# A change to a kernel

A Trainium2 kernel in raw Bass. Each change is traced through the code before it is run; then its result is given, and at the end why.

## The inputs

From the reference program:

~~~python
D_MODEL = 1024
BATCH = 1
SEQ = 256
DEPTH = 1
D_MIX = 2 * D_MODEL
ATTN_WIDTH = D_MIX // 2
SB_HEAD_DIM = 64
SB_HEADS = ATTN_WIDTH // SB_HEAD_DIM
SB_BLOCK = 128
SSD_WIDTH = D_MIX - ATTN_WIDTH
SSD_HEAD_DIM = 64
SSD_HEADS = SSD_WIDTH // SSD_HEAD_DIM
SSD_GROUPS = 2
SSD_STATE = 128
SSD_CONV_K = 4
SSD_CHUNK = 128
SSD_CONV_CH = SSD_WIDTH + 2 * SSD_GROUPS * SSD_STATE
IN_SPLITS = (ATTN_WIDTH, ATTN_WIDTH, ATTN_WIDTH, SSD_WIDTH, SSD_WIDTH,
             SSD_GROUPS * SSD_STATE, SSD_GROUPS * SSD_STATE, SSD_HEADS)
D_IN = sum(IN_SPLITS)
MEM_LEN = 256
XA_HEADS = 4
XA_HEAD_DIM = D_MODEL // XA_HEADS
D_FF = 2816
EPS = 1e-6
ATTN_HEADS = 8
ATTN_KV_HEADS = 2
ATTN_GROUP = ATTN_HEADS // ATTN_KV_HEADS
ATTN_HEAD_DIM = 64
ATTN_WIDTH_2 = ATTN_HEADS * ATTN_HEAD_DIM
KV_WIDTH = ATTN_KV_HEADS * ATTN_HEAD_DIM
WINDOW = 128
ATTN_BLOCK = 128
HGRN_HEADS = 4
HGRN_DK = 128
HGRN_DV = 128
HGRN_WIDTH = HGRN_HEADS * HGRN_DK
HGRN_V_WIDTH = HGRN_HEADS * HGRN_DV
def setup_inputs(seed=0):
    out = dict(first_inputs(seed))
    for name, value in second_inputs(seed + 1).items():
        if name != "x":
            out[name + "_2"] = value
    return out
def setup_inputs(seed=0):
    import zlib
    import numpy as np
    out = dict(_drawn_inputs(seed))
    spreads = {}
    factors = {'ffn1_pre_g': 2.783,
     'ffn1_post_g': 3.715,
     'conv_b': 3.043,
     'ssd_norm_g': 3.923,
     'attn_norm_g': 4.078,
     'mix_post_g': 3.105,
     'xa_pre_g': 3.593,
     'xa_post_g': 3.559,
     'ffn2_pre_g': 4.792,
     'ffn2_post_g': 16.88,
     'norm_mix_g_2': 5.718,
     'attn_sinks_2': 109.515,
     'hgrn_lb_logits_2': 8.0,
     'hgrn_norm_g_2': 8.0,
     'norm_ffn_g_2': 31.904,
     'norm_final_g_2': 23.091}
    for name, (base, spread) in spreads.items():
        noise = np.random.default_rng([zlib.crc32(name.encode()), seed]).standard_normal(out[name].shape)
        drawn = base * np.exp(spread * noise) if base else spread * noise
        out[name] = __import__('jax').numpy.asarray(drawn.astype(out[name].dtype))
    for name, factor in factors.items():
        out[name] = (out[name] * factor).astype(out[name].dtype)
    return out
~~~

## The kernel

This version passes the check below. Parts that the changes do not touch are left out, as marked.

~~~python
import collections
import math
from contextlib import ExitStack
import concourse.bass as bass
from concourse import mybir
F32 = mybir.dt.float32
U32 = mybir.dt.uint32
I32 = mybir.dt.int32
F32R = mybir.dt.float32r
ALU = mybir.AluOpType
ACT = mybir.ActivationFunctionType
AX = mybir.AxisListType
# ... lines 13 to 16 left out
NRAW = 4
# ... lines 18 to 29 left out
        self.engine, self.own, self.n, self.met, self.named = engine, own, 0, {}, {}
    def wait_ge(self, sem, value):
        if self.met.get(sem, 0) < value:
            self.met[sem] = value
            self.engine.wait_ge(sem, value)
    def mark(self, name=""):
        self.n += 1
        self.named.setdefault(name, []).append(self.n)
        return 1
# ... lines 39 to 96 left out
def body(nc, ctx, A, out):
    S = Signals(nc, ctx)
# ... lines 99 to 114 left out
    AR = sb("AR", [P, 14604])
# ... lines 116 to 126 left out
    XH, XL = XX[:, :, 0, :], XX[:, :, 1, :]
# ... lines 128 to 158 left out
    ROWS = ("ffn1_post_g", "mix_post_g", "xa_post_g", "ffn2_post_g", "norm_ffn_g_2", "norm_final_g_2")
# ... lines 160 to 189 left out
    Mb = [ar(2048 + 512 * i, 4, P) for i in range(2)]
    xw, st = JA[:, :], ar(1024, D)
    Lb = [ar(3072 + 512 * i, 4, P) for i in range(2)]
    Gb = [ar(12298 + 512 * i, 4, P) for i in range(2)]
    tmp = ar(13834, 512)
    qTm = ar(8192, 8, 256)
    Sx = [ar(10240 + 1024 * i, 4, 256) for i in range(2)]
    pT = ar(12288, 8, 256)
    oT = catB
    bias = ar(10752, 8, 256)
    di = AR[:, 12800:13056].bitcast(I32)
    df, ng = ar(13056, 256), ar(13312, 256)
    aq, ak, av = ar(0, 4, 256), ar(1024, 256), ar(1280, 2, 128)
    hq, kn, lf, hv, hg = ar(1536, 4, 256), ar(2560, 2, 512), ar(3584, 2, 512), ar(4608, 2, 512), ar(5632, 4, 256)
    eb, kinv, kd, aT = ar(6656, 4, 256), ar(7680, 4, 256), ar(8704, 2, 512), ar(9728, 2, 4, P)
    ga, gh = ar(10752, 8, 256), ar(2560, 8, 256)
    ST = ar(12800, 2, 4, P)
    S0, S1 = ar(6656, 8, 128), ar(7680, 8, 256)
    pT2 = ar(9728, 8, 3, P)
    ya, yh = (YY[:, 0:4, :], YY[:, 4:8, :]), (YY[:, 8:12, :], YY[:, 12:16, :])
    rb = [kinv[:, 2 * jp:2 * jp + 2, :] for jp in range(2)]
    mt = [ar(8704 + 512 * i, 2, 256) for i in range(2)]
    keys, qp = heads(XN[:, :, :].rearrange("p a b -> p (a b)"), 16), ar(1024, 4, 256)
    xn2 = (JA[:, :], ar(0, D))
    SC = [ar(8192 - 2048 * i, 16, P) for i in range(2)]
    def head_rows(i):
        return slice(14 - 2 * i, 16 - 2 * i)
    at = [10240]
    def a2(*shape):
        at[0] += math.prod(shape)
        return ar(at[0] - math.prod(shape), *shape)
    def a2u(n):
        at[0] += n
        return AU[:, at[0] - n:at[0]]
    iot = a2(16)
    ioti = a2u(16).bitcast(I32)
    un = [dict(V=a2(2, 16), I=a2u(32), IF=a2(2, 16), best=a2(16), pos=a2u(16), pp=a2u(32), pf=a2(2, 16),
               sel=a2(2, 16), idx=a2u(16), e=a2(16), s=a2(1), r=a2(1), nb=a2(1), a=a2(16), g=a2(16), w=a2(16))
          for _ in range(3)]
    cand = [a2(256), a2(256)]
    oh = a2(2, 16, 16)
    diag = [a2(P) for _ in range(8)]
    spots = [GS[:, i, :] for i in range(12)]
    AFTER_OUT = len(spots)
    spots += [a2(D), LB[:, :, :].rearrange("p a b -> p (a b)"), ar(5120, D)]
    OVER_W3 = (len(spots) - 1,)
    EARLY = len(spots)
    assert at[0] <= 14604
    SCALES = {"ffn1": 0, "mix": 1, "ffn2": 2, "mix2": 3}
    NORM = {n: i for i, n in enumerate(("ffn1_pre", "ffn1_post", "mix_pre", "mem", "ssd", "ssd1", "mix_post", "xa_pre",
                                        "xa_post", "ffn2_pre", "ffn2_post", "mix2_pre", "peer", "final"))}
    PRE = {"xa": 0}
    POST = {"ffn1": 0, "mix": 1, "xa": 2, "ffn2": 3}
    TURN = {"ffn1": 0, "mix": 1, "mem": 2, "xa": 3, "ffn2": 4, "mix2": 5, "peer": 6}
    ACC = {"ffn1": 0, "w_out": 11, "wo": 19, "ffn2": 23}
    ACC_END = {"ffn1": 11, "mix": 19, "xa": 23, "ffn2": 34}
    MEM = first["mem"]
    PQ = first["peer_q"]
    NSPLIT = PQ - 1
    def load_of(k):
        return k if k < MEM else k + 1
    WBUF = [(WH[:, i, :], WL[:, i, :]) for i in range(NCONV)]
    WBUF += [tuple(YY[:, a:a + 8, :].rearrange("p a b -> p (a b)") for a in (b, b + 8)) for b in (16, 0)]
    W2 = [first["w_out_2"] - 1] + [first["w_out_2_rest"] - 1 + i for i in range(3)]
    WBUF += [(W3[:, 0:2048], W3[:, 2048:4096])]
    buf_of = {W2[0]: 2, W2[3]: 3, W2[1]: 4}
    in_turn = [k for k in range(NSPLIT) if k not in buf_of]
    buf_of.update({k: i % NCONV for i, k in enumerate(in_turn)})
    def before_in_buf(k):
        return next((j for j in range(k - 1, -1, -1) if buf_of[j] == buf_of[k]), None)
    QW = [RAW[:, (PQ + i) % NRAW, :] for i in range(4)]
    QW += [GS[:, a + 2 * buf_of[k]:a + 2 * buf_of[k] + 2, :].rearrange("p a n -> p (a n)")
           for k in in_turn[-2:] for a in (12, 16)]
    spots += [v[:, D * r:D * r + D] for v in QW[:4] for r in range(2)]
    DVE_HI = range(first["w_in"] + 13, first["w_in"] + 19)
    gone = {}
    at_bank = {}
    LAG = 8
    SCHEDULE = [("query", 0), ("tile", (2, 0)), ("tile", (2, 1)), ("items", range(0, 6)), ("evict", 2), ("tile", (3, 0)),
                ("scores", 2), ("items", range(6, 8)), ("keep", 2), ("tile", (3, 1)), ("items", range(8, 10)), ("evict", 3),
                ("items", range(10, 11)), ("scores", 3), ("items", range(11, 13)), ("keep", 3)]
    j = 13
    for i in range(4, 8):
        t = 15 + 11 * (i - 4)
        SCHEDULE += [("items", range(j, t)), ("tile", (i, 0)), ("items", range(t, t + 2)), ("tile", (i, 1)),
                     ("items", range(t + 2, t + 4)), ("evict", i), ("items", range(t + 4, t + 5)), ("scores", i),
                     ("items", range(t + 5, t + 7)), ("keep", i)]
        j = t + 7
    SCHEDULE += [("items", range(j, 256 + LAG))]
    OPEN = {s: (0, ("out1", 3 if s in (4, 5, 6, 7) else 4 if s < AFTER_OUT else 2 if s in OVER_W3 else 1))
            for s in range(EARLY)}
    for i, j in enumerate((12, 13, 16, 20)):
        OPEN.update({EARLY + 2 * i + r: (j, ("pq_mm", i + 3)) for r in range(2)})
    SCORED = {(i, half): (1 + i + 2 * half if i < 2 else i + 3) for i in range(8) for half in range(2)}
    SHARED = range(248, 256)
    def on_pe(j):
        return j >= LAG
    slot, slot_free, pe_no, unit_done = {}, {}, {}, {}
    fills, left, ring = [0] * len(spots), {s: OPEN[s][1] for s in OPEN}, collections.deque()
    for j in range(256 + LAG):
        ring.extendleft(sorted((s for s in OPEN if OPEN[s][0] == j), key=lambda s: (s < AFTER_OUT, s < AFTER_OUT and OPEN[s][1][1], s), reverse=True))
        for table, row in (("U", j), ("V", j - LAG)):
            if not 0 <= row < 256:
                continue
            s = ring[0]
            ring.rotate(-1)
            fills[s] += 16
            slot[table, row], slot_free[table, row] = (s, fills[s]), left[s]
            if table == "U":
                left[s] = ("dot", row + 1)
            else:
                pe_no[row] = len(pe_no)
                left[s] = ("v_mm", len(pe_no))
            if table == "V" and row % 16 == 15:
                unit_done[row // 16] = len(pe_no)
    FINISH = {150: 0, 154: 1, 171: 2, 170: 3}
    CHOOSE = {max(1, 16 * m - 23): m for m in range(1, 16)}
    GATES = {max(5, 16 * m - 18): m for m in range(1, 16)}
    raw_n, raw_at = [0] * NRAW, []
    for n, src in enumerate(plan):
        raw_n[n % NRAW] += 64 if type(src) is tuple else 16
        raw_at.append(raw_n[n % NRAW])
    def both(f, i, r, up):
        return 4 * (NFF * f + i) + 2 * up + r + 1
    def pe_program():
        freed = [(S["const"], 0)] * 8
        taken = [0]
        def ring(*banks):
            n = [0]
            def nxt():
                n[0] += 1
                return banks[(n[0] - 1) % len(banks)]
            return nxt
        ball, b47, b03, b45 = ring(*range(8)), ring(4, 5, 6, 7), ring(0, 1, 2, 3), ring(5, 4)
        zb, yb, b67 = ring(0, 1, 2, 3), ring(6, 7), ring(6, 7)
        def mm(out_, lhsT, rhs, start, stop=True):
            return nc.tensor.matmul(out_, lhsT, rhs, start=start, stop=stop, skip_group_check=True)
        def mm3(out_, w, x, start, stop):
            mm(out_, w[0], x[0], start, False)
            mm(out_, w[0], x[1], False, False)
            return mm(out_, w[1], x[0], False, stop)
        def mm2(b, w, c, start, stop):
            mm(bank[b], w[0], XX[:, c, :, :].rearrange("p a b -> p (a b)"), start, False)
            return mm(bank[b][:, 0:256], w[1], XH[:, c, :], False, stop)
        def mm3x(out_, w, x, start, stop):
            mm(out_, x[0], w[0], start, False)
            mm(out_, x[1], w[0], False, False)
            return mm(out_, x[0], w[1], False, stop)
        def wait_warm(b, n):
            pe.wait_ge(*freed[b])
            pe.wait_ge(S["const"], 13)
            for _ in range(n):
                mm(bank[b], ident, cst[:, 4:8, :].rearrange("p a b -> p (a b)"), True)
        def piece(kt, gone_by):
            k = taken[0]
            taken[0] += 1
            gone[k] = gone_by
            if k:
                pe.wait_ge(S["lo"], k + 1)
            else:
                pe.wait_ge(S["lo_first"], 1)
            return operand(k, kt)
        def operand(k, kt):
            return [x.rearrange("p (k n) -> p k n", k=kt) for x in WBUF[buf_of[k]]]
        def wcols(w, c, a, n):
            return w[0][:, c, a:a + n], w[1][:, c, a:a + n]
        def xtok(x, c, half):
# ... lines 357 to 411 left out
        def turn(src, name, ready, n, banks):
            q = TURN[name]
            for pr in range(4):
# ... lines 415 to 418 left out
                for cc in range(2):
                    for half in range(2):
                        c = 2 * pr + cc
                        ins = nc.tensor.transpose(bank[i][:, cc * 256 + half * 128:cc * 256 + half * 128 + 128],
                                                  src[:, half, c * 128:(c + 1) * 128], ident)
# ... lines 424 to 1040 left out
    def act_program():
# ... lines 1042 to 1051 left out
        def square(name, half, src, to, sem, n, junk=JA):
# ... lines 1053 to 1055 left out
            nc.scalar.activation(junk[:, 0:src.shape[-1]], src, ACT.Square, accum_out=to).then_inc(act.own, act.mark("ssq"))
# ... lines 1057 to 1510 left out
    def dve_program():
# ... lines 1512 to 1561 left out
        def turn(name, gain, pairs=range(4)):
# ... lines 1563 to 1565 left out
            for pr in pairs:
                b = bank[at_bank["turn", q, pr]]
                dve.wait_ge(act.own, act.nth("tr_hi", 4 * q + pr + 1))
                for cc in range(2):
                    c = 2 * pr + cc
                    h_, src = XH[:, c, :].bitcast(F32), b[:, cc * 256:cc * 256 + 256]
                    if gain:
                        ins = nc.vector.scalar_tensor_tensor(out=XL[:, c, :], in0=src, scalar=pg(gain, c), in1=h_,
                                                             op0=ALU.mult, op1=ALU.subtract)
                    else:
                        ins = nc.vector.tensor_tensor(XL[:, c, :], src, h_, ALU.subtract)
# ... lines 1577 to 1962 left out
            nc.vector.tensor_tensor(v, two(bank[at_bank["kn_t", jp]]), v, ALU.mult).then_inc(S["kinv"], 1)
        lo()
        scaled(4)
        dve.wait_ge(S["aT_0"], 1)
        for half in range(2):
            dve.wait_ge(pe.own, pe.nth("a_mm", half + 1))
            nc.vector.copy_predicated(aT[:, half, :, :], bt_le.bitcast(U32).unsqueeze(1).broadcast_to([P, 4, P]),
                                      four(bank[half])).then_inc(S["aT"], 1)
        def state(c):
            dve.wait_ge(pe.own, pe.nth("add_mm", c + 1))
            if c == 0:
                nc.vector.tensor_copy(ST[:, 0, :, :], four(bank[0])).then_inc(S["state"], 1)
                return
            dve.wait_ge(S["state"], c)
            dve.wait_ge(pe.own, pe.nth("across", c - 1))
            for h in range(4):
                ins = nc.vector.scalar_tensor_tensor(
                    out=ST[:, c % 2, h, :], in0=ST[:, (c - 1) % 2, h, :], scalar=eb[:, h, 32 * c + 31:32 * c + 32],
                    in1=bank[c % 4][:, h * 128:h * 128 + 128], op0=ALU.mult, op1=ALU.add)
            ins.then_inc(S["state"], 1)
        state(0)
        for c in range(1, 7):
            lo()
            scaled(4 + c)
            state(c)
            if c == 5:
                lo()
        lo()
        scaled(11)
        lo()
        for jp in range(2):
            dve.wait_ge(act.own, act.nth("rb", jp + 1))
            nc.vector.scalar_tensor_tensor(out=rb[jp], in0=two(bank[4 + jp]), scalar=pg("hgrn_norm_g_2", 0), in1=rb[jp],
                                           op0=ALU.mult, op1=ALU.mult).then_inc(S["ob_n"], 1)
            dve.wait_ge(S["ob_n"], jp + 1)
            dve.wait_ge(S["hg"], 2)
            nc.vector.tensor_tensor(rb[jp], rb[jp], hg[:, 2 * jp:2 * jp + 2, :], ALU.mult).then_inc(S["yh_f"], 1)
            if jp:
                lo()
            dve.wait_ge(act.own, act.nth("yh_hi", jp + 1))
            nc.vector.tensor_tensor(yh[1][:, 2 * jp:2 * jp + 2, :], rb[jp], yh[0][:, 2 * jp:2 * jp + 2, :].bitcast(F32),
                                    ALU.subtract).then_inc(S["yh"], 1)
        def merge(p):
            i, g, m = (0, 6, 2, 4)[p], slice(2 * p, 2 * p + 2), mt[p % 2]
            a, b = ps[:, i:i + 2, 0:256], ps[:, i:i + 2, 256:512]
            dve.wait_ge(pe.own, pe.nth("proj", 8 + 2 * p + 2))
            dve.wait_ge(S["ga"], 4)
            dve.wait_ge(S["gh"], 4)
            nc.vector.tensor_tensor(a, a, ga[:, g, :], ALU.mult)
            if p >= 2:
                dve.wait_ge(S["merged"], p - 1)
            nc.vector.tensor_tensor(m, b, gh[:, g, :], ALU.mult).then_inc(dve.own, dve.mark())
            dve.wait_ge(dve.own, dve.n)
            nc.vector.tensor_tensor(m, a, m, ALU.add).then_inc(S["mg"], 1)
        def merged_lo(p):
            g = slice(2 * p, 2 * p + 2)
            dve.wait_ge(act.own, act.nth("mg_hi", p + 1))
            nc.vector.tensor_tensor(XL[:, g, :], mt[p % 2], XH[:, g, :].bitcast(F32), ALU.subtract).then_inc(S["merged"], 1)
        lo()
        merge(0)
        merge(1)
        merged_lo(0)
        lo()
        merge(2)
        merged_lo(1)
        merge(3)
        merged_lo(2)
        lo()
        merged_lo(3)
        lo()
        def turn_half(half):
            dve.wait_ge(pe.own, pe.nth("tr_half", 2 * half + 2))
            nc.vector.tensor_copy(XF[:, 4:8, half * 128:half * 128 + 128],
                                  four(bank[at_bank["turn_half", half, 1]])).then_inc(S["xf_dve"], 1)
        dve.wait_ge(S["row0"], 48)
        for nb in range(2):
            c = slice(512 * nb, 512 * nb + 512)
            dve.wait_ge(pe.own, pe.nth("out0", 4))
            dve.wait_ge(S["h2"], nb)
            nc.vector.tensor_tensor(xn2[0][:, c], bank[nb], GB[:, 0, c], ALU.mult).then_inc(S["xn"], 1)
        turn_half(0)
# ... lines 2044 to 2055 stand in the diff
            dve.wait_ge(dve.own, dve.n)
        def choose_first():
            x, c, k = un[0], cand[0], (SC[0][:, 14, :], SC[0][:, 15, :])
            I = two(x["I"])
            for a in range(2):
                dve.wait_ge(S["psc"], a + 1)
                after_own(nc.vector.max(x["V"][:, a, 0:8], k[a]))
                ins = nc.vector.max_index(I[:, a, 0:8], x["V"][:, a, 0:8], k[a])
            after_own(ins)
            nc.vector.tensor_copy(x["IF"][:, :, 0:8], I[:, :, 0:8])
            after_own(nc.vector.tensor_tensor(c[:, 0:64].rearrange("p (a b) -> p a b", a=8),
                                              x["V"][:, 0, 0:8].unsqueeze(2).broadcast_to([P, 8, 8]),
                                              x["V"][:, 1, 0:8].unsqueeze(1).broadcast_to([P, 8, 8]), ALU.add))
            after_own(nc.vector.max(x["best"][:, 0:8], c[:, 0:64]))
            after_own(nc.vector.max_index(x["pos"][:, 0:8], x["best"][:, 0:8], c[:, 0:64]))
            places(x, slice(0, 8), 3, 8)
            yield
            for a in range(2):
                after_own(nc.vector.match_replace(k[a], x["V"][:, a, 0:8], k[a], -3.0e38))
                after_own(nc.vector.max(x["V"][:, a, 8:16], k[a]))
                ins = nc.vector.max_index(I[:, a, 8:16], x["V"][:, a, 8:16], k[a])
            after_own(ins)
            yield
            nc.vector.tensor_copy(x["IF"][:, :, 8:16], I[:, :, 8:16])
            after_own(sums(x, c))
            after_own(nc.vector.match_replace(c, x["best"][:, 0:8], c, -3.0e38))
            after_own(nc.vector.max(x["best"][:, 8:16], c))
            nc.vector.max_index(x["pos"][:, 8:16], x["best"][:, 8:16], c).then_inc(S["best"], 1)
            yield
            dve.wait_ge(S["best"], 1)
            places(x, slice(8, 16), 4, 16)
            dve.wait_ge(act.own, act.nth("gate_e", 1))
            nc.vector.reciprocal(x["r"], x["s"]).then_inc(dve.own, dve.mark("gate_r"))
            yield
        def sums(x, c):
            return nc.vector.tensor_tensor(c.rearrange("p (a b) -> p a b", a=16),
                                           x["V"][:, 0, :].unsqueeze(2).broadcast_to([P, 16, 16]),
                                           x["V"][:, 1, :].unsqueeze(1).broadcast_to([P, 16, 16]), ALU.add)
        def places(x, v, bits, m):
            pp, o = two(x["pp"])[:, :, v], oh[:, :, v, 0:m]
            nc.vector.tensor_scalar(pp[:, 0, :], x["pos"][:, v], bits, None, ALU.logical_shift_right)
            after_own(nc.vector.tensor_scalar(pp[:, 1, :], x["pos"][:, v], m - 1, None, ALU.bitwise_and))
            after_own(nc.vector.tensor_copy(x["pf"][:, :, v], pp))
            dve.wait_ge(S["iota"], 2)
            after_own(nc.vector.tensor_tensor(o, x["pf"][:, :, v].unsqueeze(3).broadcast_to([P, 2, 8, m]),
                                              iot[:, 0:m].unsqueeze(1).unsqueeze(1).broadcast_to([P, 2, 8, m]), ALU.is_equal))
            after_own(nc.vector.tensor_tensor(o, o, x["IF"][:, :, 0:m].unsqueeze(2).broadcast_to([P, 2, 8, m]), ALU.mult))
            after_own(nc.vector.tensor_reduce(x["sel"][:, :, v], o, AX.X, ALU.add))
            nc.vector.scalar_tensor_tensor(out=x["idx"][:, v], in0=x["sel"][:, 0, v], scalar=128.0, in1=x["sel"][:, 1, v],
                                           op0=ALU.mult, op1=ALU.add).then_inc(dve.own, dve.mark("idx"))
        def choose(n):
            half, head = n // 8, n % 8
            x, c = un[n % 3], cand[n % 2]
            dve.wait_ge(S["psc"], SCORED[head, half] + 1)
            for a in range(2):
                top16(SC[half][:, 14 - 2 * head + a, :], x["V"][:, a, :], x["I"][:, 16 * a:16 * a + 16]).then_inc(dve.own, dve.mark())
                yield
            dve.wait_ge(dve.own, dve.n)
            nc.vector.tensor_copy(x["IF"], two(x["I"]))
            sums(x, c).then_inc(dve.own, dve.mark())
            yield
            dve.wait_ge(dve.own, dve.n)
            top16(c, x["best"], x["pos"]).then_inc(S["best"], 1)
            yield
            dve.wait_ge(S["best"], n + 1)
            nc.vector.tensor_scalar(x["pp"][:, 0:16], x["pos"], 4, None, ALU.logical_shift_right)
            nc.vector.tensor_scalar(x["pp"][:, 16:32], x["pos"], 15, None, ALU.bitwise_and).then_inc(dve.own, dve.mark())
            dve.wait_ge(dve.own, dve.n)
            nc.vector.tensor_copy(x["pf"], two(x["pp"])).then_inc(dve.own, dve.mark())
            yield
            dve.wait_ge(dve.own, dve.n)
            dve.wait_ge(S["iota"], 2)
            nc.vector.tensor_tensor(oh, x["pf"].unsqueeze(3).broadcast_to([P, 2, 16, 16]),
                                    iot.unsqueeze(1).unsqueeze(1).broadcast_to([P, 2, 16, 16]),
                                    ALU.is_equal).then_inc(dve.own, dve.mark())
            yield
            dve.wait_ge(dve.own, dve.n)
            nc.vector.tensor_tensor(oh, oh, x["IF"].unsqueeze(2).broadcast_to([P, 2, 16, 16]),
                                    ALU.mult).then_inc(dve.own, dve.mark())
            yield
# ... lines 2136 to 2227 left out
    def pool_program():
# ... lines 2229 to 2231 left out
        def rstd(name, half, dst, src):
            pool.wait_ge(S["const"], 15)
            pool.wait_ge(dve.own, dve.nth("msq", 2 * NORM[name] + half + 1))
            nc.gpsimd.tensor_tensor(dst, src, half_c[:, 0:1], ALU.pow).then_inc(S["rstd"], 1)
# ... lines 2236 to 2340 left out
    def sp_program():
        nc.sync.dma_start(H[:, 0, :], A["x"][0, 0:P, :]).then_inc(S["x0"], 16)
        def load(n):
            s, src = n % NRAW, plan[n]
            if n >= PQ + 4:
# ... lines 2346 to 2348 left out
                nc.sync.dma_start(QW[i].rearrange("p (c n) -> p c n", c=8), src).then_inc(S["raw%d" % s], 16)
# ... lines 2350 to 2354 left out
            if type(src) is tuple:
                v = RAW[:, s, :].rearrange("p (k r q n) -> p k r q n", k=8, r=2, q=2)
                for r in range(2):
                    for q in range(2):
                        nc.sync.dma_start(v[:, :, r, q, :], src[q][:, :, 64 * r:64 * r + 64]).then_inc(S["raw%d" % s], 16)
                return
            v, _ = raw_view(n)
            nc.sync.dma_start(v, src).then_inc(S["raw%d" % s], 16)
        def row_gain(i):
            src = A[ROWS[i]] if ROWS[i] == "norm_final_g_2" else A[ROWS[i]][0]
            nc.sync.dma_start(GB[:, i % 2, :], src.unsqueeze(0).broadcast_to([P, D])).then_inc(S["row%d" % (i % 2)], 16)
# ... lines 2366 to 2416 left out
~~~

## The check

Each version is built for the chip and then run in the instruction-level simulator with its race detector on. The run must end, and the outputs must be finite and agree with the reference within bounds. A version can fail by a data race, a semaphore race, a deadlock, NaN or inf, wrong values, a read of memory that it has not written, or a refusal by the build. The simulator fills memory that was never written with NaN and refuses most reads of bytes that still belong to an earlier tile.

## Change 1, to the kernel above

~~~diff
--- before.py
+++ after.py
@@ -2044,12 +2044,9 @@
         mean_sq("peer", 0, msq[:, 0:1], ssq[:, 0:1], D)
         def top16(src, v, i):
             nc.vector.max(v[:, 0:8], src)
-            nc.vector.drain()
             nc.vector.max_index(i[:, 0:8], v[:, 0:8], src)
             nc.vector.match_replace(src, v[:, 0:8], src, -3.0e38)
-            nc.vector.drain()
             nc.vector.max(v[:, 8:16], src)
-            nc.vector.drain()
             return nc.vector.max_index(i[:, 8:16], v[:, 8:16], src)
         def after_own(ins):
             ins.then_inc(dve.own, dve.mark())
~~~

### Trace

1. There is one hunk, in `top16(src, v, i)` inside `dve_program`. It deletes three `nc.vector.drain()` calls: between `max(v[:, 0:8], src)` and `max_index(i[:, 0:8], v[:, 0:8], src)`, between `match_replace(src, ...)` and `max(v[:, 8:16], src)`, and between `max(v[:, 8:16], src)` and the last `max_index`. Buffers touched are `x["V"]`, `x["I"]` or `x["pos"]`, `x["best"]`, `SC[half]` and `cand[n % 2]`. No semaphore, shape or index changes.

2. Who calls `top16`? `choose(n)` calls it with `SC[half][:, 14 - 2 * head + a, :]` for a = 0, 1, then with `top16(c, x["best"], x["pos"])`. `choose_first` spells out its own steps and does not call it. For a unit such as n = 1: half 0, head 1, `un[1]`, `cand[1]`, source rows 12 and 13. The middle unit n = 8 has half 1, head 0, `un[2]`, `cand[0]`, rows 14 and 15. The last, n = 15, has half 1, head 7, `un[0]`, `cand[1]`, rows 0 and 1. All have the same instruction sequence. The calls that start each unit are in left-out lines.

3. The new sequence for n = 1, a = 0, all on VectorE, is as follows. I1 `max` writes V[0:8] from row 12. I2 `max_index` reads V[0:8] and row 12 and writes I[0:8]. I3 `match_replace` reads V[0:8] and row 12 and writes row 12. I4 `max` reads row 12 and writes V[8:16]. I5 `max_index` reads V[8:16] and row 12 and writes I[8:16]. Only I5 carries `.then_inc(dve.own, dve.mark())`.

4. Is I1 to I2 ordered by anything else? I1 has no increment and I2 has no wait before it. The only wait in front is `dve.wait_ge(S["psc"], SCORED[head, half] + 1)`, which concerns the scores and precedes I1. The deleted drain was the only thing making I1's write of V[0:8] complete before I2 loads it. The VectorE page of the Trainium skill says that the automatic pipeline flush after an op does not make a same-engine read-after-write safe, and that measured reads came back stale without a semaphore or an intervening op. In-order issue therefore does not close this.

5. I3 to I4: the full 128-column row is rewritten by I3 and read at once by I4, with no drain or wait between. One generator resumption runs the whole of `top16`, since the `yield` comes after it returns, so no other generator's instruction or wait can be placed inside. This pair is also open. I2 to I3 is a read followed by a write of the same row, which stood without a drain in the base as well; the diff leaves that pair adjacent as before.

6. I4 to I5: V[8:16] is written and read back to back. It is the same gap as in step 4. In the third call, the same three pairs lie on `x["best"]` and the 256 columns of `c`.

7. Do the later waits help? After both calls, `dve.wait_ge(dve.own, dve.n)` stands before `tensor_copy(x["IF"], two(x["I"]))` and `sums(x, c)`. It covers I5's completion for those readers, and in-order completion carries the earlier ones. It comes after the internal pairs and so cannot order them. `S["best"]` likewise is raised only by the final `max_index` and waited for later.

8. Does the surrounding code rely on order alone for such pairs? `choose_first` has `after_own(nc.vector.max(x["V"][:, a, 0:8], k[a]))` before its `max_index`, and `after_own(nc.vector.match_replace(...))` before the next `max`. `after_own` increments `dve.own` and waits for it. `merge` likewise waits for `dve.n` before reading `a` and `m`. These are explicit completions for exactly the dependence that `top16` now leaves bare.

9. Other failures: no wait or increment went with the drains, so counts on `dve.own` and `S["best"]` are unchanged, and no hang or semaphore race arises. Operands and shapes are the same, so there is no new build refusal. Wrong values are possible from stale maxima, but they follow from the unordered access. With a race detector on, the access itself is met first.

10. Weighing: the first unit to reach `top16` should be reported as a VectorE write of `x["V"][:, 0, 0:8]` by `max` against the read by `max_index`, with nothing ordering them. This is present on every schedule. The forecast is a data race, with wrong values ranked well behind it.

Verdict before the run: it fails with a data race (chance of passing: 4 in 100).

### Result

The version failed with a data race.

~~~text
RaceCondition: Single-core race (core 0)
READ(AR) without proper synchronization with prior op WRITE(AR) which is DVE instruction #895, but this READ is only synchronized with DVE instructions through #887.
Prior Instruction I-10893 : DVE Max wait:S[psc]>=3 out=[dt.float32@AR_set+10579:[[14604, 128], [1, 8]]] in=[dt.float32@AR_set+9728:[[14604, 128], [1, 128]]] 
Current Instruction I-10894 : DVE MaxIndex out=[dt.uint32@AR_set+10611:[[14604, 128], [1, 8]]] in=[dt.float32@AR_set+10579:[[14604, 128], [1, 8]], dt.float32@AR_set+9728:[[14604, 128], [1, 128]]] 
~~~

## Trying a fix

Step 4 found this fault. I-10893, `Max`, is DVE #895 and writes AR+10579, `un[1]["V"]`. I-10894, `MaxIndex`, reads it while synchronized only through #887. Offset 9728 is `SC[0]` row 12, so n = 1. A repair must supply a completion wait or an explicit drain here and at the pairs of steps 5 and 6; `after_own` supplies the wait, without drains.

~~~diff
--- before.py
+++ after.py
@@ -2044,8 +2044,8 @@
         mean_sq("peer", 0, msq[:, 0:1], ssq[:, 0:1], D)
         def top16(src, v, i):
-            nc.vector.max(v[:, 0:8], src)
+            after_own(nc.vector.max(v[:, 0:8], src))
             nc.vector.max_index(i[:, 0:8], v[:, 0:8], src)
-            nc.vector.match_replace(src, v[:, 0:8], src, -3.0e38)
-            nc.vector.max(v[:, 8:16], src)
+            after_own(nc.vector.match_replace(src, v[:, 0:8], src, -3.0e38))
+            after_own(nc.vector.max(v[:, 8:16], src))
             return nc.vector.max_index(i[:, 8:16], v[:, 8:16], src)
         def after_own(ins):
~~~

Each of the three producers now raises `dve.own`, and VectorE waits for that count before the reader, as in `choose_first`. The last `max_index` stays returned without an increment, so the callers still attach one. The new risk is 135 more marks over 15 units: a left-out line with a fixed count on `dve.own` would shift. Printed waits use `dve.n` or `nth`, which follow the marks, so a pass is likely. Chance of passing: 92 in 100.

The patched version passed the check.

The pass bears out that completion waits can stand in for the deleted drains; the patched version was not run on a chip. The patch cures the fault: all three drains stay out, and each wait orders a write before its reader. It gives up the back-to-back issue of those pairs. No run tested the three waits apart. The count of 15 units is likely, since the calls that start them are left out.

## Why change 1 failed

The deciding rule is in the Trainium skill's VectorE page: the automatic pipeline flush does not make a same-engine read-after-write safe, and stale reads were measured on trn2. Before the change, a `nc.vector.drain()` stood between writer and reader in each of the three pairs. A chip would therefore be exposed as well, and indices could come from stale maxima. This kernel was not run on one.

The trace in hindsight. The forecast was right, and step 4 decided it; the message names the pair found there, in the unit walked in step 3. Steps 5 and 6 named two further pairs, `match_replace` to `max` and `max` to the last `max_index`. The failing run stopped at the first pair, so it does not settle those; the patched version puts a wait at both, and no run left either bare with the first one closed. Step 2 left the calls that start each unit to left-out lines, and the verdict did not depend on them. The results do not test what steps 9 and 10 say of wrong values.

To carry over. When a drain is removed between VectorE instructions, check whether any instruction after it reads what one before it wrote, adjacent or not. If so, look for a completion wait or another drain between the two, because issue order on that engine alone does not close the pair.
